# A change to a kernel

A Trainium2 kernel in raw Bass. Each change is traced through the code before it is run; then its result is given, and at the end why.

## The inputs

From the reference program:

~~~python
D_MODEL = 1024
BATCH = 1
SEQ = 1024
DEPTH = 1
DEC_BATCH = 8
DEC_SEQ = 8
PAST_LEN = 2048
PAGE_SIZE = 128
ATTN_HEADS = 8
HEAD_DIM = 64
ATTN_WIDTH = ATTN_HEADS * HEAD_DIM
N_KV_HEADS = 2
KV_GROUP = ATTN_HEADS // N_KV_HEADS
IDX_HEADS = 8
IDX_DIM = 64
INDEX_TOPK = 256
ROPE_THETA = 500000.0
Q_BLOCK = 128
CONV_CH = D_MODEL - ATTN_WIDTH
CONV_WIDTH = 31
D_FF = 4 * D_MODEL
RMS_EPS = 1e-6
LN_EPS = 1e-5
IN_SIZES = (ATTN_WIDTH, N_KV_HEADS * HEAD_DIM, N_KV_HEADS * HEAD_DIM,
            IDX_HEADS * IDX_DIM, IDX_DIM, IDX_HEADS, CONV_CH, CONV_CH)
D_IN = sum(IN_SIZES)
kernel_name = 'hymba_conformer_dsa_decoder_step'
_drawn_inputs = setup_inputs
def setup_inputs(seed: int = 0) -> dict:
    key = jax.random.key(seed)
    ks = jax.random.split(key, 24)
    n_pages = PAST_LEN // PAGE_SIZE
    n_used = DEC_BATCH * n_pages
    n_pool = n_used + n_used // 4
    nrm = jax.random.normal
    f32 = jnp.float32
    page_table = jax.random.permutation(ks[0], n_pool)[:n_used].reshape(DEC_BATCH, n_pages).astype(jnp.int32)
    return {
        'x_prompt': nrm(ks[1], (BATCH, SEQ, D_MODEL), f32),
        'x_sample': nrm(ks[2], (DEC_BATCH, DEC_SEQ, D_MODEL), f32),
        'cache_k': nrm(ks[3], (DEPTH, n_pool, PAGE_SIZE, N_KV_HEADS, HEAD_DIM), f32),
        'cache_v': nrm(ks[4], (DEPTH, n_pool, PAGE_SIZE, N_KV_HEADS, HEAD_DIM), f32),
        'cache_idx_k': nrm(ks[5], (DEPTH, n_pool, PAGE_SIZE, IDX_DIM), f32),
        'state_conv': 0.5 * nrm(ks[6], (DEPTH, DEC_BATCH, CONV_WIDTH - 1, CONV_CH), f32),
        'page_table': page_table,
        'norm_mix_pre': 1.0 + 0.05 * nrm(ks[7], (DEPTH, D_MODEL), f32),
        'w_in': nrm(ks[8], (DEPTH, D_MODEL, D_IN), f32) * D_MODEL ** -0.5,
        'conv_dw_w': nrm(ks[9], (DEPTH, CONV_WIDTH, CONV_CH), f32) * CONV_WIDTH ** -0.5,
        'conv_dw_b': 0.02 * nrm(ks[10], (DEPTH, CONV_CH), f32),
        'conv_ln_g': 1.0 + 0.05 * nrm(ks[11], (DEPTH, CONV_CH), f32),
        'conv_ln_b': 0.02 * nrm(ks[12], (DEPTH, CONV_CH), f32),
        'w_out': nrm(ks[13], (DEPTH, ATTN_WIDTH + CONV_CH, D_MODEL), f32) * (ATTN_WIDTH + CONV_CH) ** -0.5,
        'norm_mix_post': 1.0 + 0.05 * nrm(ks[14], (DEPTH, D_MODEL), f32),
        'norm_mlp_pre': 1.0 + 0.05 * nrm(ks[15], (DEPTH, D_MODEL), f32),
        'w_up': nrm(ks[16], (DEPTH, D_MODEL, D_FF), f32) * D_MODEL ** -0.5,
        'w_down': nrm(ks[17], (DEPTH, D_FF, D_MODEL), f32) * D_FF ** -0.5,
        'norm_mlp_post': 1.0 + 0.05 * nrm(ks[18], (DEPTH, D_MODEL), f32),
    }
def setup_inputs(seed=0):
    import zlib
    import numpy as np
    out = dict(_drawn_inputs(seed))
    spreads = {}
    factors = {'conv_ln_b': 3.777}
    for name, (base, spread) in spreads.items():
        noise = np.random.default_rng([zlib.crc32(name.encode()), seed]).standard_normal(out[name].shape)
        drawn = base * np.exp(spread * noise) if base else spread * noise
        out[name] = __import__('jax').numpy.asarray(drawn.astype(out[name].dtype))
    for name, factor in factors.items():
        out[name] = (out[name] * factor).astype(out[name].dtype)
    return out
~~~

## The kernel

This version passes the check below. Parts that the changes do not touch are left out, as marked.

~~~python
from contextlib import ExitStack
import numpy as np
import concourse.bass as bass
from concourse import mybir
F32 = mybir.dt.float32
BF16 = mybir.dt.bfloat16
U32 = mybir.dt.uint32
I32 = mybir.dt.int32
ALU = mybir.AluOpType
ACT = mybir.ActivationFunctionType
AX_X = mybir.AxisListType.X
P = 128
D = 1024
KC = D // P
SEQ = 1024
NB = 8
NT = 8
T = SEQ + NB * NT
RT = SEQ // P + 1
PAST = 2048
PAGE = 128
NPG = PAST // PAGE
RUN = PAST // P
KEYS = PAST + NT
HD = 64
NH = 8
NKV = 2
GRP = NH // NKV
TOPK = 256
CCH = 512
CC = CCH // P
CW = 31
HIST = CW - 1
# ... lines 34 to 38 left out
BIG = 2.0 ** 100
LOW = -3.0e38
SCALE = HD ** -0.5
GRP_COLS = (512, HD + 2 * P + NH, 512)
GRP_OFF = (0, 512, 512 + GRP_COLS[1])
# ... lines 44 to 51 left out
SEL_BLOCKS = [i for i in range(SEQ // P) if P * (i + 1) > TOPK]
# ... lines 53 to 58 left out
MK_OFF = [P * (i * (i + 1) // 2) for i in range(SEQ // P)]
# ... lines 60 to 62 left out
PH = 8
CG = P // PH
NCG = CC * PH
XP = (HIST + 2 + SEQ) // PH
XS = (HIST + 2 + NT) // PH
XT = XP + NB * XS
XRUN = XT - XS + 1
XO = T // PH
STEPS = 5
CONV_BANK = 3
NSET = len(SEL_BLOCKS) + 1
def build(nc, a, out):
    with ExitStack() as whole:
        ps = whole.enter_context(nc.psum_tensor("ps", [P, 8, 512], F32))
        bank = [ps[:, i, :] for i in range(8)]
        def sb_in(stack, name, shape, dt=F32):
            return stack.enter_context(nc.sbuf_tensor(name, shape, dt))
        def sem(name):
# ... lines 81 to 87 stand in the diff
        m["page_rep"] = sb_in(whole, "page_rep", [P, 2 * NB], I32)
        m["neghalf"] = sb_in(whole, "neghalf", [P, 1])
        with ExitStack() as qkv:
# ... lines 91 to 98 left out
            m["up"] = sb_in(qkv, "up", [P, NCG, XT])
            m["kT"] = sb_in(qkv, "kT", [P, T])
            m["v"] = sb_in(qkv, "v", [P, RT, P])
# ... lines 102 to 111 stand in the diff
                    phase_select(nc, s2, sem, sb_in, ps, bank, m, a, out)
            with ExitStack() as st:
                phase_attend(nc, st, sem, sb_in, ps, bank, m, a, out)
# ... lines 115 to 121 stand in the diff
    wi = sb_in(st, "wi", [P, RT, NH])
    XB = 3
# ... lines 124 to 135 left out
    bqi = sb_in(st, "bqi", [P, NPAIR, 2, NH, NT])
    wsel = sb_in(st, "wsel", [P, NPAIR, NB * NT])
    wtmp = sb_in(st, "wtmp", [P, NPAIR, NH])
# ... lines 139 to 145 stand in the diff
    scores = m["moT"][:, 0:CC, :].rearrange("p c t -> p (c t)")
    scoresS = m["scoresS"]
    room = m["moT"][:, CC:KC, :].rearrange("p c t -> p (c t)")
# ... lines 149 to 153 left out
    s_w = [sem(f"p_w{i}") for i in range(2)]
    s_sq = sem("p_sq")
    s_ms = sem("p_ms")
# ... lines 157 to 159 left out
    s_te = sem("p_te")
    s_z = sem("p_z")
    s_ze = sem("p_ze")
# ... lines 163 to 174 left out
    s_ke = sem("p_ke")
# ... lines 176 to 195 left out
    for kind, n in plan:
# ... lines 197 to 207 left out
    with nc.Block() as block:
        @block.sync
        def _(sp):
            w3 = a["w_rows"].rearrange("(k p) n -> p k n", p=P)
            sp.dma_start(x[:, 0, :], a["x"][0:P, :]).then_inc(s_x[0], 16)
            sp.dma_start(neghalf[:], a["neghalf"]).then_inc(s_first, 16)
            sp.dma_start(identf[:], a["identf"]).then_inc(s_first, 16)
# ... lines 215 to 225 stand in the diff
                sp.dma_start(x[0:n, i % XB, :], a["x"][i * P:i * P + n, :]).then_inc(s_x[i % XB], 16)
            for i in range(RT):
# ... lines 228 to 236 left out
        def _(pool):
# ... lines 238 to 271 left out
            def rotate(u):
                g, i = units[u]
                n, h = rows_of(i), ROT_HEADS[g]
                zz = z[0:n, u % 2, 0:h * HD].rearrange("p (h d) -> p h d", d=HD)
                x1, x2 = zz[:, :, 0:HALF], zz[:, :, HALF:ROT]
                cos = cs[0:n, 0, i, :].unsqueeze(1).broadcast_to([n, h, HALF])
                sin = cs[0:n, 1, i, :].unsqueeze(1).broadcast_to([n, h, HALF])
                t = [rt[0:n, u % 2, k, 0:h * HALF].rearrange("p (h d) -> p h d", d=HALF) for k in range(4)]
                pool.wait_ge(s_ze, u + 1)
                nc.gpsimd.tensor_tensor(t[0], x1, cos, ALU.mult).then_inc(s_ro, 1)
                nc.gpsimd.tensor_tensor(t[1], x2, sin, ALU.mult).then_inc(s_ro, 1)
                nc.gpsimd.tensor_tensor(t[2], x2, cos, ALU.mult).then_inc(s_ro, 1)
                nc.gpsimd.tensor_tensor(t[3], x1, sin, ALU.mult).then_inc(s_ro, 1)
                pool.wait_ge(s_ro, 5 * u + 4)
                nc.gpsimd.tensor_tensor(x1, t[0], t[1], ALU.subtract).then_inc(s_ro, 1)
                pool.wait_ge(s_ro, 5 * u + 5)
                nc.gpsimd.tensor_tensor(x2, t[2], t[3], ALU.add).then_inc(s_rot, 1)
# ... lines 289 to 301 left out
        def _(act):
# ... lines 303 to 309 left out
            def normalise(i):
                n = rows_of(i)
                act.wait_ge(s_rs, i + 1)
                nc.scalar.activation(x[0:n, i % XB, :], x[0:n, i % XB, :], ACT.Copy,
                                     scale=rstd[0:n, i:i + 1]).then_inc(s_xn, 1)
            def take_z(u):
                g, i = units[u]
                n = rows_of(i)
                act.wait_ge(s_z, u + 1)
# ... lines 319 to 322 left out
                src = bank[2 + u % 2]
                if g == 1:
                    nc.scalar.copy(m["v"][0:n, i, :], src[0:n, V0:V0 + P])
                    nc.scalar.copy(wi[0:n, i, :], src[0:n, W0:W0 + NH])
                nc.scalar.copy(z[0:n, u % 2, 0:GRP_COLS[g]], src[0:n, 0:GRP_COLS[g]]).then_inc(s_ze, 1)
# ... lines 328 to 334 stand in the diff
                    if n + 1 < RT:
# ... lines 336 to 356 left out
        def _(pe):
# ... lines 358 to 372 left out
            def project(u):
                g, i = units[u]
                n, w = rows_of(i), GRP_COLS[g]
                pe.wait_ge(s_w[g], 16)
                pe.wait_ge(s_te, turned[("x", i, 1)] + 1)
                if u >= 2:
# ... lines 379 to 385 stand in the diff
                n, e = rows_of(i), turned[("t", u)]
# ... lines 387 to 395 left out
            pe.wait_ge(s_te, W_EVENT)
# ... lines 397 to 422 left out
            pe.wait_ge(s_set, 2 + NPAIR)
            def head_sums(q):
# ... lines 425 to 430 left out
                last = nc.tensor.matmul(bank[c % 2][0:NB * NT, 0:n], wsel[:, pr, :], halves[:, q % 4, 0:n],
                                        start=(pr == 0), stop=(pr == NPAIR - 1))
                last.then_inc(s_sw, 1)
# ... lines 434 to 440 stand in the diff
                    head_sums(q - 1)
            head_sums(len(ssteps) - 1)
        @block.vector
        def _(dve):
            nc.vector.memset(kiL[HD:P, :].bitcast(F32), 0.0).then_inc(s_pad, 1)
            dve.wait_ge(s_first, 16 * 3)
            def take_x(i, half):
# ... lines 448 to 450 left out
                src = bank[e % 2].rearrange("p (c t) -> p c t", c=4)[:, :, 0:n]
# ... lines 452 to 483 left out
                    last = nc.vector.tensor_copy(m["kT"][:, cols], src[:, 1, :])
# ... lines 485 to 506 left out
            for k, (i, h) in enumerate(steps):
# ... lines 508 to 513 left out
                else:
                    dve.wait_ge(s_acc, k)
                    nc.vector.scalar_tensor_tensor(out=o, in0=relus[:, k % 2, 0:n], scalar=w, in1=o,
                                                   op0=ALU.mult, op1=ALU.add).then_inc(s_acc, 1)
# ... lines 518 to 522 left out
            for c, (s, n) in enumerate(key_chunks(KEYS)):
                dve.wait_ge(s_sw, NPAIR * (c + 1))
                if s < PAST:
                    nc.vector.tensor_copy(scoresS[:, s:s + n], bank[c % 2][0:NB * NT, 0:n]).then_inc(s_se, 1)
                else:
# ... lines 528 to 541 stand in the diff
    gate = stage[:, 0:768].rearrange("p (b t) -> p b t", b=2)
# ... lines 543 to 561 left out
    part = sb_in(st, "part", [P, 3, NSET], U32)
    count = sb_in(st, "count", [P, NSET])
# ... lines 564 to 573 stand in the diff
    s_c = sem("s_c")
    s_w = [sem(f"s_w{i}") for i in range(3)]
    s_h = sem("s_h")
    s_ho = sem("s_ho")
    s_dw = sem("s_dw")
    s_zero = sem("s_zero")
    s_eye = sem("s_eye")
    s_in = [sem(f"s_in{i}") for i in range(2)]
# ... lines 582 to 587 stand in the diff
    s_acnt = sem("s_acnt")
# ... lines 589 to 592 left out
    s_t = sem("s_t")
    s_tadd = sem("s_tadd")
    s_tr = sem("s_tr")
    s_te = sem("s_te")
    s_tq = sem("s_tq")
    s_tqe = sem("s_tqe")
    s_z = sem("s_z")
    s_ze = sem("s_ze")
    s_ro = sem("s_ro")
    s_rot = sem("s_rot")
    s_u = sem("s_u")
# ... lines 604 to 621 stand in the diff
        behind.setdefault(int((q + 1) * SIDE_PACE) + 1, []).append(q)
    q_behind = {int(len(uunits) * SIDE_PACE + 1.4 * (i + 1)) + 1: i for i in range(3)}
    HIST_BIT = 4
    NCB = -(-NCG // CONV_BANK)
    conv_groups = lambda k: range(CONV_BANK * k, min(CONV_BANK * (k + 1), NCG))
    HEV = 2
    with nc.Block() as block:
        @block.sync
# ... lines 630 to 640 stand in the diff
            sp.wait_ge(s_zero, 3)
            for s in range(PH):
                y0 = PH + 1 - s
                for q in range(PH):
                    sp.dma_start(dwp[s * CG:(s + 1) * CG, q * CC:(q + 1) * CC, y0:y0 + CW],
                                 a["dw"][q * CG:(q + 1) * CG, :, :]).then_inc(s_dw, 16)
            st_rows = a["state_conv"].rearrange("(b r) c -> b r c", b=NB)
            sp.dma_start(out["conv_s"][:, 0:HIST - NT, :], st_rows[:, NT:HIST, :]).then_inc(s_ho, 16)
            sp.wait_ge(s_um, len(uunits))
            sp.wait_ge(s_un, 1)
            sp.wait_ge(s_te, HEV)
            for q in range(PH):
                for s in range(PH):
                    rows, groups = slice(s * CG, (s + 1) * CG), slice(q * CC, (q + 1) * CC)
# ... lines 655 to 670 left out
            for i in range(2):
                sp.wait_ge(s_co[i], 16 * 4 * PH)
        @block.gpsimd
        def _(pool):
            nc.gpsimd.memset(usm[:], 0.0).then_inc(s_zero, 1)
# ... lines 676 to 682 stand in the diff
                pool.wait_ge(s_g, q + 1)
                wp = min(w, SEQ - t0)
# ... lines 685 to 693 left out
            pool.wait_ge(s_um, len(uunits))
# ... lines 695 to 699 left out
            def diagonal(g):
                if g >= 3:
                    pool.wait_ge(s_cg, g - 2)
                nc.gpsimd.tensor_tensor(wdiag[:, g % 3, :].rearrange("p (y c) -> p y c", c=CG),
# ... lines 704 to 714 stand in the diff
                cos = cs[0:n, 0, i, :].unsqueeze(1).broadcast_to([n, NH, HALF])
                sin = cs[0:n, 1, i, :].unsqueeze(1).broadcast_to([n, NH, HALF])
                t = [rt[0:n, i % 2, k, :].rearrange("p (h d) -> p h d", d=HALF) for k in range(4)]
                pool.wait_ge(s_ze, i + 1)
                if i >= 2:
                    pool.wait_ge(s_rot, i - 1)
                nc.gpsimd.tensor_tensor(t[0], x1, cos, ALU.mult).then_inc(s_ro, 1)
                nc.gpsimd.tensor_tensor(t[1], x2, sin, ALU.mult).then_inc(s_ro, 1)
                nc.gpsimd.tensor_tensor(t[2], x2, cos, ALU.mult).then_inc(s_ro, 1)
                nc.gpsimd.tensor_tensor(t[3], x1, sin, ALU.mult).then_inc(s_ro, 1)
                pool.wait_ge(s_ro, 5 * i + 4)
# ... lines 726 to 733 stand in the diff
                act.wait_ge(s_tr, e + 1)
                act.wait_ge(s_zero, 1)
                hb = NB // HEV
                src = bank[e].rearrange("p (c r) -> p c r", c=CC)[:, :, 0:hb * HIST].rearrange("p c (b r) -> p c b r", b=hb)
                dst = usm[:, :, :, e * hb * XS:(e + 1) * hb * XS].rearrange("p c s (b x) -> p c b x s", x=XS)
# ... lines 739 to 742 left out
                last.then_inc(s_te, 1)
            def take_turn(i):
                n = rows_of(i)
                act.wait_ge(s_tq, i + 1)
                nc.scalar.activation(m["qT"][:, :, i * P:i * P + n],
                                     bank[i % 2].rearrange("p (c t) -> p c t", c=4)[:, :, 0:n], ACT.Copy,
                                     scale=SCALE).then_inc(s_tqe, 1)
            def take_q(i):
                n = rows_of(i)
# ... lines 752 to 758 stand in the diff
                wp = min(w, SEQ - t0)
# ... lines 760 to 764 left out
                nc.scalar.copy(ua[:, q % 2, 0:w], bank[b0][:, 0:w]).then_inc(s_g, 1)
# ... lines 766 to 772 stand in the diff
            for it in range(BITS):
                act.wait_ge(s_cand, it + 1)
                for j in ACT_SETS:
                    n, sc, mk = sets[j]
                    last = nc.scalar.activation(mk, sc, ACT.Sign, bias=cand[0:n, j:j + 1].bitcast(F32),
                                                accum_out=count[0:n, j:j + 1])
# ... lines 779 to 786 left out
            act.wait_ge(s_tr, HEV + 1)
            nc.scalar.copy(tail[0:HIST, 0, :], bank[0][0:HIST, :]).then_inc(s_te, 1)
            act.wait_ge(s_tr, HEV + 2)
            nc.scalar.copy(tail[0:SROWS, 1, :], bank[1][0:SROWS, :]).then_inc(s_te, 1)
            for it in sorted(behind):
# ... lines 792 to 811 stand in the diff
                pe.wait_ge(s_h, 16)
                for e in range(HEV):
# ... lines 814 to 818 left out
            def turn_q(i):
                n = rows_of(i)
                pe.wait_ge(s_rot, i + 1)
                if i >= 2:
                    pe.wait_ge(s_tqe, i - 1)
                for c in range(GRP):
                    last = nc.tensor.transpose(bank[i % 2][:, c * P:c * P + n], z[0:n, i % 3, c * P:(c + 1) * P],
                                               identf[0:n, 0:n])
                last.then_inc(s_tq, 1)
            for q, (n, c) in enumerate(uunits):
                t0, w = TCH[n]
                pe.wait_ge(s_w[c // 2], 16)
                if q >= 3:
                    pe.wait_ge(s_g, q - 2)
# ... lines 833 to 839 stand in the diff
                    turn_history()
            def turn_new_rows():
                pe.wait_ge(s_um, len(uunits))
                pe.wait_ge(s_te, HEV)
                for c in range(CC):
                    last = nc.tensor.transpose(bank[0][0:HIST, c * P:(c + 1) * P], ulast[:, c, :], identf[:])
                last.then_inc(s_tr, 1)
# ... lines 847 to 887 stand in the diff
            for i in range(SEQ // P):
# ... lines 889 to 944 left out
            dve.wait_ge(s_cnt, counted[0])
# ... lines 946 to 951 left out
            thr = v[:].bitcast(F32)
            count_all(range(NSET), v, ALU.is_gt)
            dve.wait_ge(s_cnt, counted[0])
# ... lines 955 to 968 stand in the diff
                                             ALU.max).then_inc(s_t, 1)
                dve.wait_ge(s_t, 3 * q + 3)
# ... lines 971 to 990 stand in the diff
    kpT = sb_in(st, "kpT", [P, 2, PAST])
# ... lines 992 to 998 left out
    lnv = sb_in(st, "lnv", [P, 2, RT])
# ... lines 1000 to 1007 stand in the diff
    vpage = [vpage0, vpage1]
    prob = kpT[:].rearrange("p s n -> p (s n)")[:, 0:3 * SEQ].rearrange("p (s n) -> p s n", s=3)
# ... lines 1010 to 1018 left out
    s_z = sem("a_z")
# ... lines 1020 to 1023 left out
    s_m = sem("a_m")
    s_p = sem("a_p")
    s_t = sem("a_t")
    s_e = sem("a_e")
# ... lines 1028 to 1036 stand in the diff
    s_ke = sem("a_ke")
    s_ss = sem("a_ss")
# ... lines 1039 to 1054 left out
    s_dg = sem("a_dg")
# ... lines 1056 to 1060 left out
    NHD = len(heads)
    WIDE = 10
    turns, first_turn, wide_turn = [], [], []
# ... lines 1064 to 1070 left out
    head_turns = [[e for e, t in enumerate(turns) if t[0] == j and t[2]] for j in range(NHD)]
# ... lines 1072 to 1074 left out
    with nc.Block() as block:
        @block.sync
        def _(sp):
# ... lines 1078 to 1081 left out
        def _(pool):
            def load(cache, dst, b, s):
                pool.indirect_dma_start(out=dst, out_offset=None,
# ... lines 1085 to 1093 stand in the diff
            for b in range(4):
                load(a["cache_v"], vpage[b // 2][:, b % 2, :], b, s_vp[b // 2])
# ... lines 1096 to 1121 left out
        def _(act):
            def take_turn(e):
                j, b0, nb = turns[e]
                act.wait_ge(s_t, e + 1)
                if j >= 4:
                    act.wait_ge(s_o, j // 2 - 1)
                nc.scalar.copy(probT[:, j // 2 % 2, j % 2, b0:b0 + nb, :],
                               bank[4 + e % 2].rearrange("p (b t) -> p b t", t=P)[:, 0:nb, :]).then_inc(s_e, 1)
            def take_wide(r):
                act.wait_ge(s_t, wide_turn[r] + 1)
                if r >= 1:
                    act.wait_ge(s_am, r)
                nc.scalar.copy(rwide[:], bank[4 + wide_turn[r] % 2]).then_inc(s_e, 1)
            def query_high(r):
                i = heads[r * NH][0]
                if r >= 2:
                    act.wait_ge(s_s, NH * (r - 1))
                for kv in range(NKV):
# ... lines 1140 to 1161 stand in the diff
                if 1 <= j <= NHD:
                    for e in head_turns[j - 1]:
# ... lines 1164 to 1214 left out
        def _(pe):
            def scores(j):
                i, g, kv = heads[j]
# ... lines 1218 to 1229 stand in the diff
                pe.wait_ge(s_p, j + 1)
                for e in head_turns[j]:
                    _, b0, nb = turns[e]
# ... lines 1233 to 1237 left out
                    last.then_inc(s_t, 1)
            def values(pair):
                i, g, _ = heads[2 * pair]
# ... lines 1241 to 1250 left out
            def widen(r):
                e = wide_turn[r]
# ... lines 1253 to 1266 stand in the diff
                if 1 <= j <= NHD:
# ... lines 1268 to 1361 left out
            for k in range(NPAIR):
# ... lines 1363 to 1373 left out
                nc.tensor.transpose(bank[7][:, P:2 * P], aoS[:, k % 2, :], identf[:]).then_inc(s_sa, 1)
# ... lines 1375 to 1379 left out
        @block.vector
# ... lines 1381 to 1387 stand in the diff
                dve.wait_ge(s_o, GRP * (r + 1))
                nc.vector.tensor_tensor(moT[:, 0:GRP, i * P:(i + 1) * P],
                                        bank[6 + r % 2].rearrange("p (g t) -> p g t", t=P),
                                        rwide[:].rearrange("p (g t) -> p g t", t=P), ALU.mult).then_inc(s_am, 1)
            def query_low(r):
                i = heads[r * NH][0]
                for kv in range(NKV):
                    rows, low = slice(kv * HD, (kv + 1) * HD), slice((1 - kv) * HD, (2 - kv) * HD)
# ... lines 1396 to 1408 stand in the diff
                    n = P * (i + 1)
# ... lines 1410 to 1418 stand in the diff
                        c = j - NH
                        nc.vector.tensor_scalar(conv[:, c, :], conv[:, c, :], gvec[:, 2 * KC + c:2 * KC + c + 1], None,
                                                ALU.add).then_inc(s_cb, 1)
# ... lines 1422 to 1425 left out
            dve.wait_ge(s_z, 1)
            for kv in range(NKV):
                rows = slice(kv * HD, (kv + 1) * HD)
# ... lines 1429 to 1511 left out
def phase_out_mlp(nc, st, sem, sb_in, ps, bank, m, a, out):
    identf, moT, gvec, neghalf = m["identf"], m["moT"], m["gvec"], m["neghalf"]
# ... lines 1514 to 1516 left out
    NTC = len(TCH)
# ... lines 1518 to 1538 left out
    s_g = sem("o_g")
# ... lines 1540 to 1556 left out
    s_t = sem("o_t")
# ... lines 1558 to 1575 left out
    UPS, DNS = FG * NTC, KC * NTC
    UPG = 2 * FG
    NBK = 6
# ... lines 1579 to 1899 left out
    for pr in range(NB // 2):
# ... lines 1901 to 1972 left out
~~~

## The check

Each version is built for the chip and then run in the instruction-level simulator with its race detector on. The run must end, and the outputs must be finite and agree with the reference within bounds. A version can fail by a data race, a semaphore race, a deadlock, NaN or inf, wrong values, a read of memory that it has not written, or a refusal by the build. The simulator fills memory that was never written with NaN and refuses most reads of bytes that still belong to an earlier tile.

## Change 1, to the kernel above

~~~diff
--- before.py
+++ after.py
@@ -81,7 +81,6 @@
             return whole.enter_context(nc.semaphore(name))
         m = {}
         m["identf"] = sb_in(whole, "identf", [P, P])
-        m["identb"] = sb_in(whole, "identb", [P, P], BF16)
         m["moT"] = sb_in(whole, "moT", [P, KC, T])
         m["gvec"] = sb_in(whole, "gvec", [P, 2 * KC + CC * 3])
         m["page_row"] = sb_in(whole, "page_row", [P, NB], I32)
@@ -102,10 +101,16 @@
             m["maskS"] = sb_in(qkv, "maskS", [NB * NT, KEYS], BF16)
             m["rep"] = sb_in(qkv, "rep", [NB * NT, NB // 2, P])
             m["repb"] = sb_in(qkv, "repb", [NB * NT, NB // 2, P], BF16)
+            with ExitStack() as weights:
+                w0 = sb_in(weights, "w0", [P, KC, 512])
+            m["keys"] = sb_in(qkv, "keys", [P, 2 * NKV * SEQ], F32R)
+            m["kH"], m["kL"] = [m["keys"][:, i * NKV * SEQ:(i + 1) * NKV * SEQ].rearrange("p (k t) -> p k t", k=NKV)
+                                for i in range(2)]
             with ExitStack() as st:
                 m["hT"] = sb_in(st, "hT", [P, KC, T])
                 m["scoresS"] = sb_in(st, "scoresS", [NB * NT, KEYS])
-                m["wring"] = sb_in(st, "wring", [P, 2, KC, 512])
+                w1 = sb_in(st, "w1", [P, KC, 512])
+                m["w"] = [w0[:], w1[:]]
                 with ExitStack() as s2:
                     phase_project(nc, s2, sem, sb_in, ps, bank, m, a, out)
                 with ExitStack() as s2:
@@ -115,7 +120,7 @@
         with ExitStack() as st:
             phase_out_mlp(nc, st, sem, sb_in, ps, bank, m, a, out)
 def phase_project(nc, st, sem, sb_in, ps, bank, m, a, out):
-    identf, hT, wring, gvec, neghalf = m["identf"], m["hT"], m["wring"], m["gvec"], m["neghalf"]
+    identf, hT, wslot, gvec, neghalf = m["identf"], m["hT"], m["w"], m["gvec"], m["neghalf"]
     NPAIR = NB // 2
     qi2 = [m["qi_even"], m["qi_odd"]]
     kiH, kiL = m["kiH"], m["kiL"]
@@ -139,7 +144,7 @@
     wat = sb_in(st, "wat", [P, NPAIR])
     kiN = sb_in(st, "kiN", [P, NPAIR, NT])
     page_row = m["page_row"]
-    kiS = wring[:].rearrange("p s k n -> p (s k n)").rearrange("p (r n) -> p r n", r=NPAIR)
+    kiS = [wslot[pr // 2].rearrange("p k n -> p (k n)")[:, pr % 2 * PAST:(pr % 2 + 1) * PAST] for pr in range(NPAIR)]
     square = relus[:, 0, 0:D]
     halves = relus[:].rearrange("p a (h n) -> p (a h) n", h=2)
     wide = [ps[:, 4 + 2 * q:6 + 2 * q, :].rearrange("p b n -> p (b n)") for q in range(2)]
@@ -215,11 +220,11 @@
             sp.dma_start(gvec[:], a["gvec"]).then_inc(s_first, 16)
             for i in range(1, XB):
                 sp.dma_start(x[:, i, :], a["x"][i * P:(i + 1) * P, :]).then_inc(s_x[i], 16)
-            sp.dma_start(wring[:, 0, :, :], w3[:, :, 0:GRP_OFF[1]]).then_inc(s_w[0], 16)
+            sp.dma_start(wslot[0], w3[:, :, 0:GRP_OFF[1]]).then_inc(s_w[0], 16)
             for name, dst in (("cs", cs), ("lim", lim), ("limS", limS), ("rep", m["rep"]), ("repT", repT),
                               ("hsel", hsel)):
                 sp.dma_start(dst[:], a[name]).then_inc(s_const, 16)
-            sp.dma_start(wring[:, 1, :, 0:GRP_COLS[1]], w3[:, :, GRP_OFF[1]:GRP_OFF[2]]).then_inc(s_w[1], 16)
+            sp.dma_start(wslot[1][:, :, 0:GRP_COLS[1]], w3[:, :, GRP_OFF[1]:GRP_OFF[2]]).then_inc(s_w[1], 16)
             for i in range(XB, RT):
                 sp.wait_ge(s_tr, turned[("x", i - XB, 1)] + 1)
                 n = rows_of(i)
@@ -328,7 +333,7 @@
             def take_pages(e):
                 act.wait_ge(s_kt, e + 1)
                 pr, q = e // (NPG // 4), e % (NPG // 4)
-                nc.scalar.copy(kiS[:, pr, q * 512:(q + 1) * 512], bank[2 + e % 2]).then_inc(s_ke, 1)
+                nc.scalar.copy(kiS[pr][:, q * 512:(q + 1) * 512], bank[2 + e % 2]).then_inc(s_ke, 1)
             sum_squares(0)
             for kind, n in plan:
                 if kind == "x":
@@ -379,7 +384,7 @@
                     pe.wait_ge(s_ze, u - 1)
                 for k in range(KC):
                     last = nc.tensor.matmul(bank[2 + u % 2][0:n, 0:w], hT[:, k, i * P:i * P + n],
-                                            wring[:, g % 2, k, 0:w], start=(k == 0), stop=(k == KC - 1))
+                                            wslot[g % 2][:, k, 0:w], start=(k == 0), stop=(k == KC - 1))
                 last.then_inc(s_z, 1)
             def turn_z(u):
                 g, i = units[u]
@@ -434,7 +439,7 @@
             for q, (c, s, n, pr) in enumerate(ssteps):
                 k = len(steps) + q
                 pe.wait_ge(s_r, k - 3 if q >= 4 else len(steps))
-                keys = kiS[:, pr, s:s + n] if s < PAST else kiN[:, pr, :]
+                keys = kiS[pr][:, s:s + n] if s < PAST else kiN[:, pr, :]
                 nc.tensor.matmul(bank[4 + q % 4][:, 0:n], bqi[:, pr, :, :, :].rearrange("p a h t -> p (a h t)"),
                                  keys, start=True, stop=True).then_inc(s_s, 1)
                 if q >= 1:
@@ -528,14 +533,15 @@
                     nc.vector.tensor_tensor(scoresS[:, s:s + n], bank[c % 2][0:NB * NT, 0:n], limS[:],
                                             ALU.min).then_inc(s_se, 1)
 def phase_select(nc, st, sem, sb_in, ps, bank, m, a, out):
-    identf, hT, wring, gvec = m["identf"], m["hT"], m["wring"], m["gvec"]
+    identf, hT, wslot, gvec = m["identf"], m["hT"], m["w"], m["gvec"]
+    kT, kH, kL = m["kT"], m["kH"], m["kL"]
     moT, mask, maskS, scoresS = m["moT"], m["mask"], m["maskS"], m["scoresS"]
     up = m["up"]
     scores = moT[:, 0:CC, :].rearrange("p c t -> p (c t)")
     conv = moT[:, CC:KC, :]
     upr = conv.rearrange("p c t -> p (c t)")[:, 0:CC * PH * XP].rearrange("p (c s x) -> p c s x", c=CC, s=PH)
     usm = sb_in(st, "usm", [P, CC, PH, NB * XS])
-    wq = wring[:, 0, :, :]
+    wq = wslot[0]
     SROWS = NB * NT
     QC = GRP_COLS[2]
     stage = sb_in(st, "stage", [P, 3 * STEPS * P])
@@ -564,10 +570,10 @@
     keep = sb_in(st, "keep", [P, NSET], U32)
     keepf = sb_in(st, "keepf", [P, NSET])
     need = sb_in(st, "need", [P, NSET])
-    used = wring[:, 0, :, :].rearrange("p k n -> p (k n)")
+    used = wslot[1].rearrange("p k n -> p (k n)")
     order = used[:, 0:KEYS]
-    tie = [wring[:, 1, :, :].rearrange("p k n -> p (k n)")[:, b * KEYS:b * KEYS + KEYS // 2].bitcast(BF16)
-           for b in range(2)]
+    tie = [used[:, KEYS:KEYS + KEYS // 2].bitcast(BF16),
+           usm[:].rearrange("p c s x -> p (c s x)")[:, 0:KEYS // 2].bitcast(BF16)]
     sets = [(P, scores[:, SC_OFF[i]:SC_OFF[i] + P * (i + 1)], mask[:, MK_OFF[i]:MK_OFF[i] + P * (i + 1)])
             for i in SEL_BLOCKS] + [(SROWS, scoresS[:], maskS[:])]
     dve_sets = [j for j in range(NSET) if j not in ACT_SETS]
@@ -582,6 +588,8 @@
     s_dg = sem("s_dg")
     s_cg = sem("s_cg")
     s_ce = sem("s_ce")
+    s_ms = sem("s_ms")
+    s_kh = sem("s_kh")
     s_co = [sem(f"s_co{i}") for i in range(2)]
     s_init = sem("s_init")
     s_cnt = sem("s_cnt")
@@ -604,18 +612,29 @@
     s_g = sem("s_g")
     s_um = sem("s_um")
     s_un = sem("s_un")
+    EVENTS = [("q", 0), ("q", 1), ("q", 2), ("c", 0), ("q", 3), ("c", 1), ("q", 4), ("c", 2), ("c", 3), ("q", 5),
+              ("c", 4), ("c", 5), ("q", 6), ("c", 6), ("q", 7), ("c", 7), ("q", 8), ("c", 8), ("c", 9), ("c", 10)]
+    turn_after = {}
+    for e, (kind, i) in enumerate(EVENTS):
+        if kind == "q":
+            turn_after.setdefault(min(max(e + 2, 5), len(EVENTS) - 1), []).append(i)
     TIE_ORDER = [NSET - 1] + list(reversed(range(NSET - 1)))
-    def tie_parts(j):
+    def tie_sources(j):
         n, sc, mk = sets[j]
         if j < NSET - 1:
-            return [(slice(0, sc.shape[1]), mk, sc)]
-        past = lambda x: x[:, 0:PAST].rearrange("n (r p) -> n p r", r=RUN)
-        return [(slice(0, PAST), past(mk), past(sc)), (slice(PAST, KEYS), mk[:, PAST:], sc[:, PAST:])]
-    def shaped(j, x, s):
+            return [(slice(0, sc.shape[1]), sc)]
+        return [(slice(0, PAST), sc[:, 0:PAST].rearrange("n (r p) -> n p r", r=RUN)), (slice(PAST, KEYS), sc[:, PAST:])]
+    def tie_targets(j):
+        n, sc, mk = sets[j]
+        if j < NSET - 1:
+            return [(slice(0, sc.shape[1]), mk)]
+        return [(slice(0, PAST), mk[:, 0:PAST].rearrange("n (r p) -> n r p", r=RUN)), (slice(PAST, KEYS), mk[:, PAST:])]
+    def shaped(j, x, s, view):
         x = x[0:sets[j][0], s]
-        return x.rearrange("n (p r) -> n p r", r=RUN) if j == NSET - 1 and s.start == 0 else x
+        return x.rearrange(view, r=RUN) if j == NSET - 1 and s.start == 0 else x
     CONSTS = 6
     BITS = 31
+    COUNTS = BITS + 3
     uunits = [(n, c) for c in range(CC) for n in range(len(TCH))]
     behind = {}
     for q in range(len(uunits)):
@@ -630,11 +649,11 @@
         def _(sp):
             wr = a["w_rows"].rearrange("(k p) n -> p k n", p=P)
             wu = a["w_u"].rearrange("(k p) n -> p k n", p=P)
-            sp.dma_start(wring[:, 0, :, :], wu[:, :, 0:512]).then_inc(s_w[0], 16)
+            sp.dma_start(wslot[0], wu[:, :, 0:512]).then_inc(s_w[0], 16)
             for name, dst in (("bits", bits), ("allones", allones), ("start", start), ("goal", goal),
                               ("causal", causal), ("cs", cs)):
                 sp.dma_start(dst[:], a[name]).then_inc(s_c, 16)
-            sp.dma_start(wring[:, 1, :, :], wu[:, :, 512:1024]).then_inc(s_w[1], 16)
+            sp.dma_start(wslot[1], wu[:, :, 512:1024]).then_inc(s_w[1], 16)
             sp.dma_start(hist[:], a["state_conv"].rearrange("(s r) c -> r s c", s=2)).then_inc(s_h, 16)
             sp.wait_ge(s_u, len(uunits) // 2)
             sp.dma_start(wq, wr[:, :, GRP_OFF[2]:]).then_inc(s_w[2], 16)
@@ -676,7 +695,6 @@
             nc.gpsimd.memset(upr[:, :, :, 0:(HIST + 2) // PH], 0.0).then_inc(s_zero, 1)
             nc.gpsimd.memset(dwp[:], 0.0).then_inc(s_zero, 1)
             nc.gpsimd.tensor_copy(m["repb"][:], m["rep"][:])
-            nc.gpsimd.tensor_copy(m["identb"][:], identf[:])
             pool.wait_ge(s_c, 16 * CONSTS)
             for q, (n, c) in enumerate(uunits):
                 t0, w = TCH[n]
@@ -704,11 +722,7 @@
                                         eye[:].unsqueeze(1).broadcast_to([P, STEPS * PH, CG]),
                                         dwp[:, g, :].unsqueeze(2).broadcast_to([P, STEPS * PH, CG]),
                                         ALU.mult).then_inc(s_dg, 1)
-            pool.wait_ge(s_eye, 1)
-            pool.wait_ge(s_dw, 16 * PH * PH)
-            for g in range(3):
-                diagonal(g)
-            for i in range(RT):
+            def rotate(i):
                 n = rows_of(i)
                 zz = z[0:n, i % 3, :].rearrange("p (h d) -> p h d", d=HD)
                 x1, x2 = zz[:, :, 0:HALF], zz[:, :, HALF:ROT]
@@ -726,8 +740,19 @@
                 nc.gpsimd.tensor_tensor(x1, t[0], t[1], ALU.subtract).then_inc(s_ro, 1)
                 pool.wait_ge(s_ro, 5 * i + 5)
                 nc.gpsimd.tensor_tensor(x2, t[2], t[3], ALU.add).then_inc(s_rot, 1)
-            for g in range(3, NCG):
+            pool.wait_ge(s_eye, 1)
+            pool.wait_ge(s_dw, 16 * PH * PH)
+            for g in conv_groups(0):
                 diagonal(g)
+            for kind, i in EVENTS:
+                if kind == "q":
+                    rotate(i)
+                elif i >= 1:
+                    for g in conv_groups(i):
+                        diagonal(g)
+            pool.wait_ge(s_z, RT)
+            for kv in range(NKV):
+                nc.gpsimd.memset(kL[(1 - kv) * HD:(2 - kv) * HD, kv, :].bitcast(F32), 0.0)
         @block.scalar
         def _(act):
             def take_history(e):
@@ -752,7 +777,7 @@
                 act.wait_ge(s_z, i + 1)
                 if i >= 3:
                     act.wait_ge(s_tq, i - 2)
-                nc.scalar.copy(z[0:n, i % 3, :], bank[2 + i % 6][0:n, 0:QC]).then_inc(s_ze, 1)
+                nc.scalar.copy(z[0:n, i % 3, :], bank[2 + EVENTS.index(("q", i)) % 6][0:n, 0:QC]).then_inc(s_ze, 1)
             def take_u(q):
                 n, c = uunits[q]
                 t0, w = TCH[n]
@@ -766,7 +791,7 @@
             def take_conv(k):
                 g0, ng = conv_groups(k).start, len(conv_groups(k))
                 act.wait_ge(s_cg, g0 + ng)
-                src = bank[2 + (RT + k) % 6][:, 0:CONV_BANK * XRUN].rearrange("p (g x) -> p g x", x=XRUN)[:, 0:ng, :]
+                src = bank[2 + EVENTS.index(("c", k)) % 6][:, 0:CONV_BANK * XRUN].rearrange("p (g x) -> p g x", x=XRUN)[:, 0:ng, :]
                 nc.scalar.copy(up[:, g0:g0 + ng, 0:SEQ // PH], src[:, :, 0:SEQ // PH])
                 late = src[:, :, SEQ // PH:].rearrange("p g (b x) -> p g b x", x=XS)[:, :, :, XS - 1]
                 nc.scalar.copy(up[:, g0:g0 + ng, SEQ // PH:XO], late).then_inc(s_ce, 1)
@@ -792,20 +817,25 @@
                 if it >= BITS:
                     for q in behind[it]:
                         take_u(q)
+            def scale_masks():
+                act.wait_ge(s_cnt, COUNTS)
+                for j in TIE_ORDER:
+                    mk = sets[j][2]
+                    nc.scalar.activation(mk, mk, ACT.Copy, scale=BIG, bias=-BIG).then_inc(s_ms, 1)
             taken = [i for it, i in q_behind.items() if it < BITS]
-            for i in range(RT + 3):
-                if i < RT and i not in taken:
+            for e, (kind, i) in enumerate(EVENTS):
+                if kind == "c":
+                    take_conv(i)
+                elif i not in taken:
                     take_q(i)
-                if i >= 3:
-                    take_turn(i - 3)
-            for k in range(NCB - 3):
-                take_conv(k)
-            for q, j in enumerate(TIE_ORDER):
-                act.wait_ge(s_tadd, q + 1)
-                mk = sets[j][2]
-                nc.scalar.activation(mk, mk, ACT.Copy, scale=BIG, bias=-BIG)
-            for k in range(NCB - 3, NCB):
-                take_conv(k)
+                for q in turn_after.get(e, ()):
+                    take_turn(q)
+                if e == 4:
+                    scale_masks()
+            act.wait_ge(s_z, RT)
+            for kv in range(NKV):
+                for half in (kv, 1 - kv):
+                    nc.scalar.copy(kH[half * HD:(half + 1) * HD, kv, :], kT[kv * HD:(kv + 1) * HD, 0:SEQ]).then_inc(s_kh, 1)
         @block.tensor
         def _(pe):
             def turn_history():
@@ -833,7 +863,7 @@
                 for half in range(2):
                     col = (c % 2) * 2 * P + half * P
                     for k in range(KC):
-                        last = nc.tensor.matmul(bank[2 + 2 * (q % 3) + half][:, 0:w], wring[:, c // 2, k, col:col + P],
+                        last = nc.tensor.matmul(bank[2 + 2 * (q % 3) + half][:, 0:w], wslot[c // 2][:, k, col:col + P],
                                                 hT[:, k, t0:t0 + w], start=(k == 0), stop=(k == KC - 1))
                 last.then_inc(s_u, 1)
                 if q == 1:
@@ -847,41 +877,41 @@
                 for c in range(CC):
                     last = nc.tensor.transpose(bank[1][0:SROWS, c * P:(c + 1) * P], unew[:, c, :], identf[:])
                 last.then_inc(s_tr, 1)
-            pe.wait_ge(s_w[2], 16)
-            for i in range(RT):
+            def bank_free(e):
+                if e < 6:
+                    pe.wait_ge(s_g, len(uunits) - 2 + e // 2)
+                else:
+                    kind, i = EVENTS[e - 6]
+                    pe.wait_ge(s_ze if kind == "q" else s_ce, i + 1)
+            def project_q(e, i):
                 n = rows_of(i)
-                if i >= 6:
-                    pe.wait_ge(s_ze, i - 5)
-                else:
-                    pe.wait_ge(s_g, len(uunits) - 2 + i // 2)
+                bank_free(e)
                 for k in range(KC):
-                    last = nc.tensor.matmul(bank[2 + i % 6][0:n, 0:QC], hT[:, k, i * P:i * P + n], wq[:, k, :],
+                    last = nc.tensor.matmul(bank[2 + e % 6][0:n, 0:QC], hT[:, k, i * P:i * P + n], wq[:, k, :],
                                             start=(k == 0), stop=(k == KC - 1))
                 last.then_inc(s_z, 1)
-                if i == 5:
-                    turn_new_rows()
-                    pe.wait_ge(s_te, HEV + 2)
-                    turn_q(0)
-                    turn_q(1)
-                if i >= 5:
-                    turn_q(i - 3)
-            def conv_bank(k):
-                if k < 6:
-                    pe.wait_ge(s_ze, RT + k - 5)
-                else:
-                    pe.wait_ge(s_ce, k - 5)
+            def convolve(e, k):
+                bank_free(e)
                 for g in conv_groups(k):
                     pe.wait_ge(s_in[g // CC // 4], 16 * 8 * PH)
                     pe.wait_ge(s_dg, g + 1)
-                    o = bank[2 + (RT + k) % 6][:, (g % CONV_BANK) * XRUN:(g % CONV_BANK + 1) * XRUN]
+                    o = bank[2 + e % 6][:, (g % CONV_BANK) * XRUN:(g % CONV_BANK + 1) * XRUN]
                     for j in range(STEPS):
                         last = nc.tensor.matmul(o, wdiag[:, g % 3, j * P:(j + 1) * P], up[:, g, j:j + XRUN],
                                                 start=(j == 0), stop=(j == STEPS - 1))
                     last.then_inc(s_cg, 1)
-            for k in range(NCB):
-                conv_bank(k)
-                if k < 3:
-                    turn_q(RT - 3 + k)
+            pe.wait_ge(s_w[2], 16)
+            for e, (kind, i) in enumerate(EVENTS):
+                if kind == "q":
+                    project_q(e, i)
+                else:
+                    convolve(e, i)
+                if e == 3:
+                    turn_new_rows()
+                if e == 5:
+                    pe.wait_ge(s_te, HEV + 2)
+                for q in turn_after.get(e, ()):
+                    turn_q(q)
         @block.vector
         def _(dve):
             dve.wait_ge(s_c, 16 * CONSTS)
@@ -955,14 +985,16 @@
             nc.vector.tensor_scalar(need[:], count[:], -1.0, float(TOPK), ALU.mult, ALU.add).then_inc(s_t, 1)
             dve.wait_ge(s_t, 1)
             dve.wait_ge(s_u, len(uunits))
-            dve.wait_ge(s_z, RT)
+            for i in range(2):
+                dve.wait_ge(s_in[i], 16 * 8 * PH)
             for q, j in enumerate(TIE_ORDER):
                 n, sc, mk = sets[j]
                 w = sc.shape[1]
                 if q >= 2:
                     dve.wait_ge(s_tadd, q - 1)
-                for s, _, src in tie_parts(j):
-                    last = nc.vector.tensor_scalar(shaped(j, tie[q % 2], s), src, thr[0:n, j:j + 1], None, ALU.is_equal)
+                for s, src in tie_sources(j):
+                    last = nc.vector.tensor_scalar(shaped(j, tie[q % 2], s, "n (p r) -> n p r"), src, thr[0:n, j:j + 1],
+                                                   None, ALU.is_equal)
                 last.then_inc(s_t, 1)
                 dve.wait_ge(s_t, 3 * q + 2)
                 nc.vector.tensor_tensor_scan(order[0:n, 0:w], tie[q % 2][0:n, 0:w], tie[q % 2][0:n, 0:w], 0.0, ALU.add,
@@ -971,20 +1003,27 @@
                 nc.vector.scalar_tensor_tensor(out=tie[q % 2][0:n, 0:w], in0=order[0:n, 0:w], scalar=need[0:n, j:j + 1],
                                                in1=tie[q % 2][0:n, 0:w], op0=ALU.is_le, op1=ALU.mult).then_inc(s_t, 1)
                 dve.wait_ge(s_t, 3 * q + 4)
-                for s, dst, _ in tie_parts(j):
-                    last = nc.vector.tensor_tensor(dst, dst, shaped(j, tie[q % 2], s), ALU.add)
+                dve.wait_ge(s_ms, q + 1)
+                for s, dst in tie_targets(j):
+                    last = nc.vector.scalar_tensor_tensor(out=dst, in0=shaped(j, tie[q % 2], s, "n (p r) -> n r p"),
+                                                          scalar=BIG, in1=dst, op0=ALU.mult, op1=ALU.add)
                 last.then_inc(s_tadd, 1)
+            for kv in range(NKV):
+                rows = slice(kv * HD, (kv + 1) * HD)
+                dve.wait_ge(s_kh, 2 * kv + 1)
+                nc.vector.tensor_tensor(kL[rows, kv, :], kT[rows, 0:SEQ], kH[rows, kv, :], ALU.subtract)
 def phase_attend(nc, st, sem, sb_in, ps, bank, m, a, out):
     gvec, neghalf = m["gvec"], m["neghalf"]
     conv = m["moT"][:, CC:KC, :]
-    identf, identb, moT, mask, maskS = m["identf"], m["identb"], m["moT"], m["mask"], m["maskS"]
+    identf, moT, mask, maskS = m["identf"], m["moT"], m["mask"], m["maskS"]
+    kH, kL = m["kH"], m["kL"]
     qT, kT, v, repb = m["qT"], m["kT"], m["v"], m["repb"]
     NPAIR = NB // 2
     NBLK = SEQ // P
     F32R = mybir.dt.float32r
     mx = sb_in(st, "mx", [P, 4])
     rsum = sb_in(st, "rsum", [P, 2, NH])
-    rinv = sb_in(st, "rinv", [P, 2, NH])
+    rinv = sb_in(st, "rinv", [P, NH * HD])
     page_row = m["page_row"]
     kpage = sb_in(st, "kpage", [P, 2, RUN * P])
     vpage0 = sb_in(st, "vpage0", [P, 2, RUN * P])
@@ -1000,8 +1039,6 @@
     rwide = sb_in(st, "rwide", [P, GRP * P])
     with ExitStack() as prompt:
         qS = sb_in(prompt, "qS", [P, 2, NKV, GRP, P], F32R)
-        kH = sb_in(prompt, "kH", [P, NKV, SEQ], F32R)
-        kL = sb_in(prompt, "kL", [P, NKV, SEQ], F32R)
     with ExitStack() as sample:
         sq = sb_in(sample, "sq", [P, CC, 384])
     vpage1 = m["up"][:].rearrange("p g x -> p (g x)")[:, 0:2 * RUN * P].rearrange("p (b n) -> p b n", b=2)
@@ -1028,9 +1065,6 @@
     s_o = sem("a_o")
     s_ri = sem("a_ri")
     s_am = sem("a_am")
-    s_kh = sem("a_kh")
-    s_kz = sem("a_kz")
-    s_kl = sem("a_kl")
     s_qh = sem("a_qh")
     s_ql = sem("a_ql")
     s_kt = sem("a_kt")
@@ -1085,9 +1119,6 @@
                                         in_=cache.rearrange("a (q r) c -> (a q) (r c)", r=RUN),
                                         in_offset=bass.IndirectOffsetOnAxis(ap=page_row[:, b:b + 1], axis=0)
                                         ).then_inc(s, 16)
-            for kv in range(NKV):
-                nc.gpsimd.memset(kL[(1 - kv) * HD:(2 - kv) * HD, kv, :].bitcast(F32), 0.0).then_inc(s_kz, 1)
-            pool.wait_ge(s_kz, NKV)
             nc.gpsimd.memset(bq[:], 0.0).then_inc(s_z, 1)
             for b in range(2):
                 load(a["cache_k"], kpage[:, b, :], b, s_kp[b])
@@ -1140,22 +1171,16 @@
                     rows = slice(kv * HD, (kv + 1) * HD)
                     nc.scalar.copy(qS[rows, r % 2, kv, :, :], qT[rows, :, i * P:(i + 1) * P]).then_inc(s_qh, 1)
             query_high(0)
-            for kv in range(NKV):
-                for half in (kv, 1 - kv):
-                    nc.scalar.copy(kH[half * HD:(half + 1) * HD, kv, :], kT[kv * HD:(kv + 1) * HD, 0:SEQ]).then_inc(s_kh, 1)
             for j in range(NHD + 3):
                 if j < NHD:
                     i, g, kv = heads[j]
                     n = P * (i + 1)
                     act.wait_ge(s_m, j + 1)
-                    if j >= 3:
-                        act.wait_ge(s_t, head_turns[j - 3][-1] + 1)
                     r = j // NH
                     if j % NH == 0 and r >= 2:
                         act.wait_ge(s_ri, r - 1)
-                    nc.scalar.activation(prob[:, j % 3, 0:n],
-                                         ps[:, 2 * (j % 2):2 * (j % 2) + 2, :].rearrange("p b n -> p (b n)")[:, 0:n],
-                                         ACT.Exp, bias=mx[:, j % 4:j % 4 + 1],
+                    nc.scalar.activation(prob[:, j % 3, 0:n], prob[:, j % 3, 0:n], ACT.Exp, scale=-1.0,
+                                         bias=mx[:, j % 4:j % 4 + 1],
                                          accum_out=rsum[:, r % 2, g * NKV + kv:g * NKV + kv + 1]).then_inc(s_p, 1)
                     if j % NH == 2 and r + 1 < NBLK:
                         query_high(r + 1)
@@ -1218,12 +1243,11 @@
                 if j % NH == 0:
                     pe.wait_ge(s_ql, 2 * (j // NH + 1))
                 if j >= 2:
-                    pe.wait_ge(s_p, j - 1)
+                    pe.wait_ge(s_m, j - 1)
                 q = qS[:, j // NH % 2, kv, g, :]
                 for c, (s, n) in enumerate(key_chunks(P * (i + 1))):
                     o = bank[2 * (j % 2) + c][:, 0:n]
-                    nc.tensor.matmul(o, identb[:], mask[:, MK_OFF[i] + s:MK_OFF[i] + s + n], start=True, stop=False)
-                    nc.tensor.matmul(o, q, kH[:, kv, s:s + n], start=False, stop=False)
+                    nc.tensor.matmul(o, q, kH[:, kv, s:s + n], start=True, stop=False)
                     last = nc.tensor.matmul(o, q, kL[:, kv, s:s + n], start=False, stop=True)
                 last.then_inc(s_s, 1)
             def turn(j):
@@ -1253,14 +1277,9 @@
                 pe.wait_ge(s_ri, r + 1)
                 pe.wait_ge(s_e, e - 1)
                 for g in range(GRP):
-                    for kv in range(NKV):
-                        h = g * NKV + kv
-                        last = nc.tensor.matmul(bank[4 + e % 2][kv * HD:(kv + 1) * HD, g * P:(g + 1) * P],
-                                                rinv[:, r % 2, h:h + 1].broadcast_to([P, HD]), identf[:],
-                                                start=True, stop=True)
+                    last = nc.tensor.transpose(bank[4 + e % 2][:, g * P:(g + 1) * P], rinv[:, g * P:(g + 1) * P],
+                                               identf[:])
                 last.then_inc(s_t, 1)
-            pe.wait_ge(s_kh, 2 * NKV)
-            pe.wait_ge(s_kl, NKV)
             for j in range(NHD + 3):
                 if j < NHD:
                     scores(j)
@@ -1381,7 +1400,10 @@
         def _(dve):
             def invert(r):
                 dve.wait_ge(s_p, NH * (r + 1))
-                nc.vector.reciprocal(rinv[:, r % 2, :], rsum[:, r % 2, :]).then_inc(s_ri, 1)
+                if r >= 1:
+                    dve.wait_ge(s_t, wide_turn[r - 1] + 1)
+                nc.vector.reciprocal(rinv[:].rearrange("p (h d) -> p h d", d=HD),
+                                     rsum[:, r % 2, :].unsqueeze(2).broadcast_to([P, NH, HD])).then_inc(s_ri, 1)
             def place(r):
                 i = heads[r * NH][0]
                 dve.wait_ge(s_e, wide_turn[r] + 1)
@@ -1396,13 +1418,7 @@
                     dve.wait_ge(s_qh, NKV * r + kv + 1)
                     nc.vector.tensor_tensor(qS[low, r % 2, kv, :, :], qT[rows, :, i * P:(i + 1) * P],
                                             qS[rows, r % 2, kv, :, :], ALU.subtract).then_inc(s_ql, 1)
-            dve.wait_ge(s_kz, NKV)
             query_low(0)
-            for kv in range(NKV):
-                rows = slice(kv * HD, (kv + 1) * HD)
-                dve.wait_ge(s_kh, 2 * kv + 1)
-                nc.vector.tensor_tensor(kL[rows, kv, :], kT[rows, 0:SEQ], kH[rows, kv, :],
-                                        ALU.subtract).then_inc(s_kl, 1)
             for j in range(NHD + 6):
                 if j < NHD:
                     i, g, kv = heads[j]
@@ -1410,9 +1426,13 @@
                     dve.wait_ge(s_s, j + 1)
                     if j >= 4:
                         dve.wait_ge(s_p, j - 3)
-                    nc.vector.tensor_reduce(mx[:, j % 4:j % 4 + 1],
-                                            ps[:, 2 * (j % 2):2 * (j % 2) + 2, :].rearrange("p b n -> p (b n)")[:, 0:n],
-                                            AX_X, ALU.max, negate=True).then_inc(s_m, 1)
+                    if j >= 3:
+                        dve.wait_ge(s_t, head_turns[j - 3][-1] + 1)
+                    nc.vector.tensor_tensor_reduce(
+                        out=prob[:, j % 3, 0:n],
+                        in0=ps[:, 2 * (j % 2):2 * (j % 2) + 2, :].rearrange("p b n -> p (b n)")[:, 0:n],
+                        in1=mask[:, MK_OFF[i]:MK_OFF[i] + n], scale=-1.0, scalar=-LOW, op0=ALU.add, op1=ALU.min,
+                        accum_out=mx[:, j % 4:j % 4 + 1]).then_inc(s_m, 1)
                     if j % NH == 3 and j // NH + 1 < NBLK:
                         query_low(j // NH + 1)
                     if NH <= j < NH + CC:
~~~

### Trace

1. The diff in order:
 - `build`: `identb` goes. `wring` (32 KiB) splits into `w0` in a closed scope, `keys` (float32r) behind it, and `w1` in `st`.
 - `phase_project`: `wring` becomes `wslot`; `kiS` becomes four views.
 - `phase_select` names: `used`/`order`/`tie` move to slot 1 and `usm`; new `s_ms`, `s_kh`, `EVENTS`, `turn_after`, `COUNTS`; `tie_parts` splits in two.
 - Pool (select): rotations and diagonals follow `EVENTS`; a `kL` memset is added.
 - Act (select): PSUM banks follow the event index; `scale_masks` and the `kH` copies are added.
 - PE (select): projections, convolution and `turn_q` follow `EVENTS`.
 - DVE (select): the `s_z` wait becomes `s_in`; it waits `s_ms`, adds the ties and writes `kL`.
 - `phase_attend`: mask matmul, `kH`/`kL` building and their semaphores go; DVE masks into `prob`; `rinv` becomes [P, 512].

2. Do `w0` and `keys` match in bytes? `w0` is 8·512·4 = 16384 B per partition. `keys` is 2·2·1024·4 = 16384 B. The name `F32R` is used in `build`, where its definition would lie in lines left out (91 to 98); a local one is printed in `phase_attend`. Not decided here.
 In attend, `kH` and `kL` leave `prompt` (16 KiB) and `keys` adds 16 KiB. `rinv` grows from 64 to 2048 B and `identb` frees 256 B, a net 1728 B. The total cannot be formed.

3. `kiS`: each slot holds 8·512 = 4096 elements, two runs of PAST = 2048. Pairs 0 and 1 take slot 0, pairs 2 and 3 slot 1. Every index fits.

4. Tie buffers. `order` takes 2056 of slot 1's 4096 words and `tie[0]` the next 1028, to 3084. Slot 1's last reader is the u projection, closed by `dve.wait_ge(s_u, len(uunits))`.
 `tie[1]` takes 1028 words of `usm`, which has 4·8·40 = 1280. The DMAs that spread `usm` into `up` are followed through `dve.wait_ge(s_in[i], 16 * 8 * PH)`, the same count that PE uses. Their bodies are left out; 4 values of q × 8 of s × 2 sources gives 64, which fits.

5. `keys` over `wq`: pool and act both wait `s_z, RT` before touching `kL`/`kH`, so all nine projections have read slot 0. DVE's subtract waits `s_kh, 2 * kv + 1`: the first copy of each `kv` is `half == kv`, the rows read. The memset fills the other 64 partitions. No overlap.

6. PSUM by event. Units: 4 channels × 3 chunks = 12. For e < 6, `s_g >= 10 + e // 2`; units 9, 10, 11 sit in banks 2-3, 4-5, 6-7, so e = 0,1 need 10, e = 2,3 need 11 and e = 4,5 need 12. For e = 6 the wait is on `EVENTS[0]`, the previous user of bank 2. The event rotation itself is consistent.

7. `turn_after`, with `min(max(e + 2, 5), 19)`. Event indices: q0 0, q1 1, q2 2, c0 3, q3 4, c1 5, q4 6, c2 7. So q0, q1, q2 all give 5; q3 (e = 4) gives 6; q4 gives 8; q8 (e = 16) gives 18. The first transposes are issued at e = 5, after that event's own work, since `for q in turn_after.get(e, ())` stands below `convolve(e, i)`.

8. PE by hand.
 - e = 0, 1, 2: q0, q1, q2; `s_z` reaches 3.
 - e = 3: convolve c0, groups 0 to 2, needs `s_dg` 1 to 3; then `turn_new_rows`.
 - e = 4: project q3; `s_z` = 4.
 - e = 5: `convolve(5, 1)`, groups 3 to 5. For g = 3, `pe.wait_ge(s_dg, g + 1)` is `s_dg >= 4`. Only then follow `s_te, HEV + 2` and `turn_q(0)`.

9. Who brings `s_dg` to 4? Pool runs `for g in conv_groups(0): diagonal(g)`, giving 3. Then in `EVENTS` order: rotate(0), rotate(1), rotate(2), c0 (skipped by `elif i >= 1`), rotate(3), and only then c1's diagonals 3, 4, 5. `rotate(3)` begins with `pool.wait_ge(s_ze, i + 1)`, that is `s_ze >= 4`. Pool's waits are met in program order, so diagonal(3) is not issued until `s_ze` is 4.

10. Who brings `s_ze` to 4? Act's `take_q(3)`, at e = 4 in its own event loop (the count loop takes no i above 2, as `q_behind` has range(3)). Its lines: `act.wait_ge(s_z, i + 1)`, met by step 8, then `if i >= 3: act.wait_ge(s_tq, i - 2)`, that is `s_tq >= 1`. The wait protects `z[0:n, i % 3, :]`: q3 reuses q0's slot.

11. Who brings `s_tq` to 1? Only `turn_q(0)`, by `last.then_inc(s_tq, 1)`. By step 7 it is issued after `convolve(5, 1)`. Could another `turn_q` run earlier? The smallest key of `turn_after` is 5, so none does.
 The ring closes: PE at c1 waits `s_dg >= 4`; pool holds diagonal(3) behind rotate(3), which waits `s_ze >= 4`; act holds that behind `s_tq >= 1`; PE holds `turn_q(0)` behind c1.

12. Did the old order have this ring? Pool did diagonals 0 to 2, all nine rotations, then the rest, while PE issued `turn_q` from i = 5 with no convolution among the projections. Putting c1 ahead of the first transposes, and q3's rotation ahead of c1's diagonals, makes the cycle. No timing avoids it: all four waits are unconditional.

13. Remaining places, briefly. `scale_masks` waits `s_cnt >= 34`; the count lines are partly left out, and it follows the blocked `take_q(3)` anyway. In attend, `prob[j % 3]` is now written by DVE, and the wait on `head_turns[j - 3]` moved there with it. The score bank is released by `s_m, j - 1`, since DVE alone reads it. `rinv` is guarded by `s_t, wide_turn[r - 1] + 1`. None of that is reached.

14. Weighing: steps 8 to 11 give a certain hang in the select phase, on every schedule. The open points, the unseen `F32R` definition and the SBUF total, could only make the build stop sooner, and no printed line shows that they do. The forecast is a deadlock among PE, pool and act.

Verdict before the run: it deadlocks (chance of passing: 3 in 100).

### Result

The version deadlocked.

~~~text
DeadlockException: Deadlock detected!
simulate(): machine quiescent with 42 timeline(s) still parked — deadlock:
  core 0 I-1990: parked on SemWait { wait: SyncWait { sync_type: semaphore, id: 148, ant_name: Some("s_ce"), wait_mode: sem_ge_imm, wait_value: Some(2), wait_reg: None }, receive_overhead_ns: 0 }
  core 0 I-2142: parked on SemWait { wait: SyncWait { sync_type: semaphore, id: 167, ant_name: Some("s_ze"), wait_mode: sem_ge_imm, wait_value: Some(4), wait_reg: None }, receive_overhead_ns: 8 }
  core 0 I-2463: parked on SemWait { wait: SyncWait { sync_type: semaphore, id: 164, ant_name: Some("s_tq"), wait_mode: sem_ge_imm, wait_value: Some(1), wait_reg: None }, receive_overhead_ns: 8 }
[cut]
~~~

## Trying a fix

Steps 8 to 11 found it: `s_ze` 4 is pool's `rotate(3)`, `s_tq` 1 is act's `take_q(3)`. PE's line is cut; `s_ce` 2 likely belongs to left-out sync lines. The repair can issue `turn_q(0)` before `convolve(5, 1)`, after the tails leave banks 0 and 1.

~~~diff
--- before.py
+++ after.py
@@ -618,5 +618,5 @@
     for e, (kind, i) in enumerate(EVENTS):
         if kind == "q":
-            turn_after.setdefault(min(max(e + 2, 5), len(EVENTS) - 1), []).append(i)
+            turn_after.setdefault(min(max(e + 2, 4), len(EVENTS) - 1), []).append(i)
     TIE_ORDER = [NSET - 1] + list(reversed(range(NSET - 1)))
     def tie_sources(j):
@@ -909,5 +909,5 @@
                 if e == 3:
                     turn_new_rows()
-                if e == 5:
+                if e == 4:
                     pe.wait_ge(s_te, HEV + 2)
                 for q in turn_after.get(e, ()):
~~~

At e = 4 PE turns q0 to q2 with rotations 0 to 2 already possible; `s_tq` 1 frees `take_q(3)`, then `rotate(3)` and the diagonals of c1. `take_turn(0)` gives the `s_tqe` that `turn_q(2)` needs. Later queries 4 to 8 need `s_tq` 2 to 6, all issued earlier. The tail wait moves along. Risks are `COUNTS` = 34 against left-out counting lines and the untested attend phase; passing remains likelier. Chance of passing: 77 in 100.

The patched version failed with a data race.

~~~text
RaceCondition: Serialization hazard (Pool instruction with Q7 core 4 writing SBUF partitions 64-79 then Pool instruction with Q7 core 0 writing SBUF partitions 64-79): the earlier instruction is Pool instruction #249 and engine Pool is only synchronized with Pool instructions through #246 when the current instruction issues; two Q7 cores both reading, or both writing, the same 16 SBUF partitions at the same time can corrupt data and hang the Pool engine (seen on trn2 hardware). Make the Pool engine wait for the earlier instruction's completion before it issues the current one.
Earlier instruction:
I-2258 :  PL TensorTensor wait:S[s_cg]>=29 out=[dt.float32@stage_set+640:[[1920, 128], [1, 640]]] in=[dt.float32@eye_set:[[16, 128], [0, 40], [1, 16]], dt.float32@dwp_set+1240:[[1280, 128], [1, 40], [0, 16]]] op=AluOpType.mult  update:S[s_dg]++1
Current instruction:
[cut]
~~~

### A second try, on top of the first

The first fault is gone: I-2258 waits `s_cg` 29, so it is `diagonal(31)`, past the old ring. The race it hid now shows. Instruction #249 covers 128 partitions, so Q7 core 4 writes 64-79. The current instruction is cut; by order it is the `kL` memset for `kv` 0, which change 1 added: it starts at partition 64, and cores count from there, so core 0 writes 64-79. `pool.wait_ge(s_z, RT)` counts only PE's projections and leaves the last three diagonals, #247 to #249, unfinished. A wait for all NCG increments of `s_dg` covers them. It belongs before the memset loop, where it holds up no diagonal. The two memsets write separate halves and need no wait between them. The `bq` memset in attend also lost its `s_kz` wait, but stands behind the block's end.

~~~diff
--- before.py
+++ after.py
@@ -752,4 +752,5 @@
                         diagonal(g)
             pool.wait_ge(s_z, RT)
+            pool.wait_ge(s_dg, NCG)
             for kv in range(NKV):
                 nc.gpsimd.memset(kL[(1 - kv) * HD:(2 - kv) * HD, kv, :].bitcast(F32), 0.0)
~~~

The 32 diagonals raise `s_dg` by one each, so the wait for NCG = 32 ends only when #249 has completed, and it follows all of them, so it cannot deadlock. The `bq` memset relies on the block's end to finish the `kL` memsets, as `repb` already does for its readers. The attend phase, masked in `prob` by DVE and not yet run, remains the main risk; its counts agree by hand. Chance of passing: 77 in 100.

The patched version passed the check.

The run confirms that both faults are gone: the ring, and the overlap of Pool's last diagonals with the `kL` memset (not run on a chip). The patch cures both and keeps the change. It gives up what the memset could overlap with the last three diagonals, order that the rule requires. No run tested the hunk that moves the `s_te` wait alone. The count 34 for `COUNTS`, which rests on left-out lines, held in this run.

## Why change 1 failed

The rule for the first fault comes from the code: each engine meets its waits in program order. The Trainium skill (Debugging Trainium Hangs) counts an unsatisfiable set of semaphore waits as a cause of hangs. A chip would likely hang too (not run). Before the change, no convolution stood between the first q projections and `turn_q(0)`.

The second fault has another rule. In a Pool compute instruction the Q7 cores are counted from the operand's start partition, so two instructions that start at different partitions can put different cores on the same 16. The Trainium skill (GPSIMD Engine Reference) states that consecutive Pool instructions are no barrier between cores, and asks for a semaphore wait where one reads partitions that another core wrote. The message applies the same need to two cores that both read, or both write, the same 16 partitions, even at different bytes, as `wdiag` and `kL` are here. Before the change the `kL` memsets stood in attend, behind the block's end, and `pool.wait_ge(s_kz, NKV)` parted them from the `bq` memset.

The trace in hindsight. The forecast was right, and by the real cause. Steps 8 to 11 decided it. The message bears out the `s_ze` and `s_tq` waits; the `s_dg` wait is not in its uncut part. One count is off: step 12 speaks of four waits, but the ring has three (`s_dg`, `s_ze`, `s_tq`), and its fourth link is PE's program order. The result settles step 2's doubts about `F32R` and the space, since the version was built and ran. Step 4 rested on left-out DMA bodies for the 64 count and step 6 on an unprinted chunk count. The trace missed a second fault: step 5 found no overlap around `keys`, but looked only at bytes and at readers of slot 0, not at which Q7 cores the memset shares partitions with after the diagonals. The patched version passed, so what step 13 left unreached, the attend phase included, holds in this check.

To carry over. When a change interleaves two job streams over several in-order engines, walk every engine's event list to the first reuse of a ring slot, and check that the increment freeing that slot does not stand, on its own engine, behind a wait that only work queued behind the slot's next use can meet. When it also moves a Pool instruction that starts at another partition, compare its Q7 cores with those of the Pool instructions still unfinished before it.
